# A change to a kernel

A Trainium2 kernel in raw Bass. Each change is traced through the code before it is run; then its result is given, and at the end why.

## The inputs

From the reference program:

~~~python
D_MODEL = 1024
BATCH = 1
SEQ = 2048
DEPTH = 1
ATTN_HEADS = 8
KV_HEADS = 2
Q_PER_KV = ATTN_HEADS // KV_HEADS
HEAD_DIM = 64
D_ATTN = ATTN_HEADS * HEAD_DIM
D_KV = KV_HEADS * HEAD_DIM
WINDOW = 128
BLOCK = 128
NUM_BUCKETS = 32
MAX_DISTANCE = 128
D_SSM = 512
SSM_GROUP = 16
N_SSM_GROUPS = D_SSM // SSM_GROUP
SSM_STATE = 64
N_DIRS = 2
N_BRANCHES = 2
EPS = 1e-6
NEG_INF = -1e30
D_IN = D_ATTN + 2 * D_KV + D_ATTN + 2 * D_SSM + N_BRANCHES * D_MODEL
SPLITS = (D_ATTN,
          D_ATTN + D_KV,
          D_ATTN + 2 * D_KV,
          2 * D_ATTN + 2 * D_KV,
          2 * D_ATTN + 2 * D_KV + D_SSM,
          2 * D_ATTN + 2 * D_KV + 2 * D_SSM)
D_MIX = D_MODEL
ATTN_HEADS_2 = 4
QK_NOPE_DIM = 128
QK_ROPE_DIM = 64
QK_HEAD_DIM = QK_NOPE_DIM + QK_ROPE_DIM
V_HEAD_DIM = 128
ATTN_WIDTH = ATTN_HEADS_2 * V_HEAD_DIM
Q_LORA_RANK = 256
KV_LORA_RANK = 128
ROPE_THETA = 10000.0
Q_BLOCK = 128
LRU_WIDTH = D_MIX - ATTN_WIDTH
LRU_HEADS = 4
CONV_WIDTH = 4
LRU_C = 8.0
def setup_inputs(seed=0):
    out = dict(first_inputs(seed))
    for name, value in second_inputs(seed + 1).items():
        if name != "x":
            out[name + "_2"] = value
    return out
def setup_inputs(seed=0):
    import zlib
    import numpy as np
    out = dict(_drawn_inputs(seed))
    spreads = {}
    factors = {'norm_gain': 5.748,
     'b_gate': 8.0,
     'attn_sink': 8.0,
     'ssm_a_re': 64.0,
     'ssm_a_im': 2.793,
     'ssm_log_dt': 2.903,
     'ssm_b_re': 3.746,
     'ssm_b_im': 3.616,
     'ssm_c_re': 3.399,
     'ssm_c_im': 3.391,
     'b_glu': 8.0,
     'norm1_g_2': 3.147,
     'q_a_norm_2': 7.001,
     'kv_a_norm_2': 4.613,
     'q_norm_2': 8.0,
     'k_norm_2': 8.0,
     'lru_ba_2': 28.549,
     'lru_bx_2': 20.953,
     'attn_out_norm_2': 11.848,
     'lru_out_norm_2': 11.089,
     'b_router_group_2': 17.292,
     'b_router_expert_2': 20.927,
     'conv_b_2': 2.756,
     'norm2_g_2': 4.729}
    for name, (base, spread) in spreads.items():
        noise = np.random.default_rng([zlib.crc32(name.encode()), seed]).standard_normal(out[name].shape)
        drawn = base * np.exp(spread * noise) if base else spread * noise
        out[name] = __import__('jax').numpy.asarray(drawn.astype(out[name].dtype))
    for name, factor in factors.items():
        out[name] = (out[name] * factor).astype(out[name].dtype)
    return out
~~~

## The kernel

This version passes the check below. Parts that the changes do not touch are left out, as marked.

~~~python
from contextlib import ExitStack
import numpy as np
import concourse.bass as bass
from concourse import mybir
F32 = mybir.dt.float32
I32 = mybir.dt.int32
U32 = mybir.dt.uint32
ALU = mybir.AluOpType
ACT = mybir.ActivationFunctionType
AX = mybir.AxisListType
ADD, SUB, MUL, MAX, MIN = ALU.add, ALU.subtract, ALU.mult, ALU.max, ALU.min
S, D, EPS = 2048, 1024, 1e-6
NT = S // 128
# ... lines 14 to 18 left out
class Queues:
# ... lines 20 to 30 left out
    def do(self, e, f, *waits):
        self.count[e] += 1
        self.items[e].append((waits, f, e, 1))
        return (e, self.count[e])
    def dma(self, e, key, out, in_, *waits):
        self.sem(key)
        self.count[key] += 16
        self.items[e].append((waits, lambda q: q.dma_start(out, in_), key, 16))
        return (key, self.count[key])
    def dmaf(self, e, key, f, *waits):
        self.sem(key)
        self.count[key] += 16
        self.items[e].append((waits, f, key, 16))
        return (key, self.count[key])
    def last(self, e):
        return (e, self.count[e])
    def emit(self, e, eng):
        seen = {}
        def wait(w):
# ... lines 50 to 56 left out
            if v > seen.get(k, 0):
                eng.wait_ge(self.sems[k], v)
# ... lines 59 to 65 left out
def build(nc, T, out):
    ctx = ExitStack()
    with ctx:
        Q = Queues(nc, ctx)
        arena = ctx.enter_context(nc.sbuf_tensor("arena", [128, 207 * 256], F32))
        pst = ctx.enter_context(nc.psum_tensor("pst", [128, 8, 512], F32))
        def reg(kb, *shape):
            o = int(round(kb * 256))
            n = 1
            for x in shape:
                n *= x
            assert o + n <= 207 * 256, (kb, shape)
            v = arena[:, o:o + n]
            if len(shape) == 2:
                v = v.rearrange("p (a b) -> p a b", a=shape[0])
            if len(shape) == 3:
                v = v.rearrange("p (a b c) -> p a b c", a=shape[0], b=shape[1])
            return v
# ... lines 84 to 86 left out
        zad = dram("zad", [NT, 128, 512])
        zsd = dram("zsd", [4, 128, S])
        sgd = dram("sgd", [16, 128, S])
        lrd = dram("lrd", [4, 128, S])
# ... lines 91 to 93 left out
        def pe(f, *w):
            return Q.do("pe", f, *w)
        def ve(f, *w):
            return Q.do("ve", f, *w)
        def ac(f, *w):
            return Q.do("ac", f, *w)
        def po(f, *w):
            return Q.do("po", f, *w)
        def vs(f, *w):
            return Q.do("ve", f, Q.last("ve"), *w)
        def ps(f, *w):
            return Q.do("po", f, Q.last("po"), *w)
        def bank(i, n=512):
            return pst[:, i, 0:n]
        fr = [None] * 8
        def mm(o, pairs, *w):
            def f(t):
                for i, (l, r) in enumerate(pairs):
                    x = t.matmul(o, l, r, start=(i == 0), stop=(i == len(pairs) - 1))
                return x
            return pe(f, *w)
        def trs(pairs, *w):
            def f(t):
                for o, i in pairs:
                    x = t.transpose(o, i, ident[0:i.shape[0], 0:i.shape[0]])
                return x
            return pe(f, *w)
        flip = [0]
        def evac(o, i, *w, scale=None, bias=None, eng=None):
            flip[0] += 1
            e = eng or ("ac" if flip[0] % 2 else "ve")
            if e == "ac":
                if scale is None and bias is None:
                    return ac(lambda q: q.activation(o, i, ACT.Copy), *w)
                return ac(lambda q: q.activation(o, i, ACT.Identity, bias=0.0 if bias is None else bias,
                                                 scale=1.0 if scale is None else scale), *w)
            if scale is None and bias is None:
                return ve(lambda q: q.tensor_copy(o, i), *w)
            if bias is None:
                return ve(lambda q: q.tensor_scalar(o, i, scale, None, MUL), *w)
            return ve(lambda q: q.tensor_scalar(o, i, 1.0 if scale is None else scale, bias, MUL, ADD), *w)
        def tt(o, a, b, op, *w):
            return vs(lambda q: q.tensor_tensor(o, a, b, op), *w)
        def ts(o, a, s1, s2, o1, o2, *w):
            return vs(lambda q: q.tensor_scalar(o, a, s1, s2, o1, o2), *w)
        def stt(o, a, s, b, o1, o2, *w):
            return vs(lambda q: q.scalar_tensor_tensor(out=o, in0=a, scalar=s, in1=b, op0=o1, op1=o2), *w)
        def square_sum(junk, i, acc, *w):
            return ac(lambda q: q.activation(junk, i, ACT.Square, accum_out=acc), *w)
        SM = 192
        ident = reg(SM, 128)
        ones = reg(SM + 0.5, 128)
        tri = reg(SM + 1, 128)
        fgains = reg(SM + 1.5, 64)
        modc = reg(SM + 1.75, 32)
        small = reg(SM + 2, 512)
        gate1 = reg(SM + 4, 1024)
        gate2 = reg(SM + 8, 1024)
        cols = reg(SM + 12, 256)
# ... lines 153 to 155 left out
        t_ones = po(lambda q: q.memset(ones, 1.0))
# ... lines 157 to 160 left out
        t_fg = Q.dma("sp", "fg", fgains, T["fgains"])
# ... lines 162 to 172 left out
        WS = [reg(128, 4096), reg(144, 4096)]
        wf = [None, None]
        wn = [0]
        def wload(src, *w):
            i = wn[0] % 2
            wn[0] += 1
            n = src.shape[1]
            t = Q.dma("sp", f"w{i}", WS[i][:, 0:n], src, wf[i], *w)
            return i, WS[i][:, 0:n], t
        hT = reg(0, 8, S)
# ... lines 183 to 191 left out
        for j in range(4):
# ... lines 193 to 198 left out
            for k in range(8):
# ... lines 200 to 202 left out
                fr[b] = evac(hT[:, k, j * 512:(j + 1) * 512], bank(b), t, t_fg, scale=fgains[:, k:k + 1])
        t_h = [Q.last("ac"), Q.last("ve")]
# ... lines 205 to 208 left out
        wi, w, tw = wload(T["w_u"])
        w3 = w.rearrange("p (k n) -> p k n", k=8)
        for hf in range(2):
            for s in range(8):
                b = 4 + (s % 4)
                t = mm(bank(b), [(hT[:, k, hf * 1024 + s:hf * 1024 + 1024:8], w3[:, k, :]) for k in range(8)],
                       tw, t_h, fr[b])
                fr[b] = evac(Ust[:, hf, :, s * 16:s * 16 + 16], bank(b).rearrange("p (g c) -> p g c", g=32), t,
                             eng="ac")
        wf[wi] = t
        tu = [Q.last("ac")]
        for g in range(0, G, 2):
            b = (g // 2) % 4
            t = trs([(bank(b)[:, (2 * u + hf) * 128:(2 * u + hf + 1) * 128],
                      Ust[:, hf, g + u, :]) for u in range(2) for hf in range(2)], tu, fr[b])
# ... lines 224 to 229 stand in the diff
        dcol = reg(168.875, 32)
        coef = reg(169, 2, 64)
        Uj = reg(169.5, 2, 8, 64)
# ... lines 233 to 238 left out
        def exph(x, em, ex, a, b, c, *w):
            ts(a, x, 1.4426950408889634, None, MUL, ALU.bypass, *w)
            ts(a, a, -126.0, 127.0, MAX, MIN)
            ts(a, a, MAGIC, None, ADD, ALU.bypass)
            ts(a, a, MAGIC, None, SUB, ALU.bypass)
            stt(b, a, -0.693359375, x, MUL, ADD)
            stt(b, a, 2.12194440e-4, b, MUL, ADD)
            ts(c, b, 1.0 / 40320, None, MUL, ALU.bypass)
            for k in (5040, 720, 120, 24, 6, 2, 1):
                stt(c, c, 1.0 / k, b, ADD, MUL)
# ... lines 249 to 251 left out
            ts(a, a, -1.0, None, ADD, ALU.bypass)
# ... lines 253 to 268 left out
        ta = ac(lambda q: q.activation(sh, s2, ACT.Sin, scale=0.5), t)
        ta = ac(lambda q: q.activation(sq, s2, ACT.Sin, scale=0.25), t)
# ... lines 271 to 308 left out
        for j in range(11):
# ... lines 310 to 316 left out
            if j < 10:
                tt(s3, co, so, MUL)
                tt(s1, so, so, MUL)
# ... lines 320 to 410 stand in the diff
            return ps(lambda q: q.tensor_tensor(o, a, b, op), *w)
        pwd = dram("pwd", [G, 128, 864])
        rotd = dram("rotd", [G, 128, 1024])
# ... lines 414 to 423 left out
        for q4 in range(8):
            c8_ = slice(8 * q4, 8 * q4 + 8)
            tbc = Q.dma("sp", "bc", BC.rearrange("p a b c -> p (a b c)"), T["bc"][q4], fB, t_prm)
            B1, B2, C1, C2 = (BC[:, k, :, :] for k in range(4))
            ts(B2, B2, sgn[:, 1:2], None, MUL, ALU.bypass, tbc, t_sg)
            ts(C1, C1, sgn[:, 0:1], None, MUL, ALU.bypass)
            ts(C2, C2, -1.0, None, MUL, ALU.bypass)
# ... lines 431 to 465 left out
            dst = pwd[4 * q4:4 * q4 + 4]
# ... lines 467 to 473 left out
        t_prep = [Q.last("ve"), fB]
# ... lines 475 to 498 left out
        t_rotall = [rotations(), Q.last("po")]
# ... lines 500 to 507 left out
        def s5():
# ... lines 509 to 526 left out
            def first(g):
                i = g % 2
                BA, CA, _ = views(g)
                def f(t):
                    for s in range(8):
                        t.matmul(bank(0)[:, 16 * s:128], Bpad[i][:, 0, 112 - 16 * s:240 - 16 * s],
                                 CA[:, 0, 0:128 - 16 * s], start=(s == 0), stop=False)
                    for s in range(8):
                        x = t.matmul(bank(0)[:, 0:16 * (s + 1)], Bpad[i][:, 1, 112 - 16 * s:240 - 16 * s],
                                     CA[:, 1, 128 - 16 * s:144], start=False, stop=(s == 7))
                    return x
# ... lines 538 to 547 left out
            def states(g):
# ... lines 549 to 553 left out
                    def f(t, d=d, u_=u_):
                        t.matmul(bank(2 + d)[:, 0:256], BPT[i][:, d, 0:128], u_, start=True, stop=True)
                        return t.matmul(bank(2 + d)[:, 256:512], BPT[i][:, d, 128:256], u_, start=True, stop=True)
# ... lines 557 to 567 left out
                for d in range(2):
                    for r in range(2):
                        o = Gs[:, r, 0, 1:257] if d == 0 else Gs[:, r, 1, 255::-1]
                        t = ve(lambda q, o=o, d=d, r=r: q.tensor_tensor(o, Wst[d], e[:, r, d, :], MUL), x[d],
                               t_y[g - 1], t_z)
                fR_[i] = t
                return t
            def outp(g, t_g):
                i = g % 2
                _, CA, QA = views(g)
                def f(t):
                    for h in range(2):
                        o = bank(4)[:, h * 128:(h + 1) * 128]
                        t.matmul(o, Ug[:, g, h * 128:(h + 1) * 128], Ms[i], start=True, stop=False)
                        for d, lo in ((0, 16), (1, 0)):
                            for r, A_ in enumerate((CA, QA)):
                                x = t.matmul(o, Gs[:, r, d, h * 128 + d:h * 128 + d + 128], A_[:, d, lo:lo + 128],
                                             start=False, stop=(d == 1 and r == 1))
                    return x
                t_y[g] = pe(f, t_ms[g], t_g, fr[4])
                fP_[i] = t_y[g]
# ... lines 589 to 595 stand in the diff
            yield
            for g in range(G):
                t_g = states(g)
                yield
                if g + 1 < G:
                    first(g + 1)
                yield
                yield
                outp(g, t_g)
                if g + 2 < G:
# ... lines 606 to 622 stand in the diff
        tg = None
        for h in range(2):
            for s in range(0, 8, 2):
                tg = ac(lambda q, h=h, s=s: q.activation(Yst[:, h, s:s + 2, :], Yst[:, h, s:s + 2, :],
                                                         ACT.Gelu_apprx_tanh), t_s5)
        for h in range(2):
            for m in range(4):
                for s in range(0, 8, 4):
# ... lines 631 to 633 left out
                    dst = yT[:, m, h * 1024:(h + 1) * 1024].rearrange("p (n t) -> p t n", t=8)[:, s:s + 4, :]
                    fr[b] = evac(dst, bank(b).rearrange("p (t n) -> p t n", t=4), t, t_s5)
        t_yt = [Q.last("ac"), Q.last("ve"), Q.last("pe")]
        bgl = cols[:, 80:88]
        t_bl = Q.dma("sp", "bgl", bgl[:, 0:4], T["b_gluc"])
        t_blh = vs(lambda q: q.tensor_scalar(bgl[:, 0:4], bgl[:, 0:4], 0.5, None, MUL), t_bl)
        wi, w, tw = wload(T["w_glu"])
        w3 = w.rearrange("p (k n) -> p k n", k=4)
        n = 0
        for m in range(4):
            for u in range(4):
                b = 4 + u
                us = slice(u * 512, (u + 1) * 512)
# ... lines 647 to 650 left out
                fr[b] = t = ac(lambda q, o=o, b=b, m=m: q.activation(o, bank(b), ACT.Tanh, scale=0.5,
                                                                     bias=bgl[:, m:m + 1]), t, t_blh, t_yt)
# ... lines 653 to 656 left out
        wf[wi] = Q.last("pe")
# ... lines 658 to 662 left out
        wi, w, tw = wload(T["w_q"])
        w3 = w.rearrange("p (k n) -> p k n", k=8)
# ... lines 665 to 670 left out
        wf[wi] = Q.last("pe")
        wi, w, tw = wload(T["w_kv"])
        w3 = w.rearrange("p (k n) -> p k n", k=8)
# ... lines 674 to 677 left out
        for j in range(4):
# ... lines 679 to 683 left out
            fr[b] = evac(V[:, 4 * j:4 * j + 4, :].rearrange("p a b -> p (a b)"), bank(b), t, t_glu)
        wf[wi] = Q.last("pe")
        t_qkv = [Q.last("ac"), Q.last("ve"), Q.last("pe")]
        oh = reg(188, 512)
        tab = reg(190, 8)
        nsk = cols[:, 88:96]
        brow = reg(185.5, 512)[0:8, :]
        bias = reg(144, 8, 384)
        t1 = Q.dma("sp", "oh", oh[0:33, :], T["onehot"], t_glu)
        t2 = Q.dma("sp", "tab", tab[0:32, :], T["rel"], t_glu)
        t3 = Q.dma("sp", "nsk", nsk, T["sink"])
        t = vs(lambda q: q.memset(tab[32:33, :], -BIG), t_glu)
        t_sk = vs(lambda q: q.tensor_scalar(nsk, nsk, -1.0, None, MUL), t3)
        t = mm(bank(3)[0:8, :], [(tab[0:33, :], oh[0:33, :])], t1, t2, t, fr[3])
        fr[3] = t = ac(lambda q: q.activation(brow, bank(3)[0:8, :], ACT.Copy, scale=-1.0), t)
# ... lines 699 to 701 left out
        src = bass.AP(tensor=bd.tensor, offset=0, ap=[[1, 128], [512, 8], [1, 384]])
        t_bR = Q.dma("sp", "bias", biasR, src, t, wf[0], wf[1])
        t = po(lambda q: q.memset(rid, 0.0), fr[3])
        t_rid = po(lambda q: q.affine_select(out=rid, in_=rid, compare_op=ALU.not_equal, fill=1.0, base=-127,
                                             pattern=[[1, 128]], channel_multiplier=1), t)
        for h in range(8):
# ... lines 708 to 713 stand in the diff
        Ob = [reg(183.5, 512), reg(185.5, 512)]
        Zb = [reg(188, 512), reg(190, 512)]
        mx = cols[:, 96:112]
        rs = cols[:, 112:128]
        es = cols[:, 128:144]
        jobs = [(n, h) for n in range(NT) for h in range(8)]
        kr = lambda n: (max(0, n - 1), min(NT, n + 2))
# ... lines 721 to 723 left out
        def a_score(i):
# ... lines 725 to 730 left out
            rows = slice(kv * 64, kv * 64 + 64)
            t = pe(lambda q: q.matmul(o, qT[rows, tile, n * 128:(n + 1) * 128], kT[rows, k0 * 128:k1 * 128],
                                      start=True, stop=True), t_qkv, fr[b])
# ... lines 734 to 736 left out
            fr[b] = t = ve(lambda q: q.tensor_tensor_reduce(p, o, bias[:, h, c0:c0 + nk], 1.0, nsk[:, h:h + 1], ADD,
# ... lines 738 to 752 left out
        def a_pv(i):
# ... lines 754 to 757 left out
            fPT[i % 2] = tO[n] = mm(bank(ob)[:, h * 64:(h + 1) * 64],
                                    [(PT[i % 2][:, u * 128:(u + 1) * 128], V[:, k0 + u, kv * 64:kv * 64 + 64])
                                     for u in range(k1 - k0)], tPT[i], fr[ob] if h == 0 else None)
        def a_scale(n):
# ... lines 762 to 765 left out
            t2 = ve(lambda q: q.tensor_tensor(e8, mx[:, a:a + 8], nsk, SUB), tsm[i])
            t2 = ac(lambda q: q.activation(e8, e8, ACT.Exp), t2)
            tt(e8, e8, rs[:, a:a + 8], ADD, t2)
# ... lines 769 to 774 left out
        def a_finish(n):
            o = Ob[n % 2]
# ... lines 777 to 782 stand in the diff
            if 0 <= i - 2 < len(jobs):
                a_transpose(i - 2)
            if 0 <= i - 3 < len(jobs):
                a_pv(i - 3)
            if i >= 11 and (i - 11) % 8 == 0:
# ... lines 788 to 799 stand in the diff
        fs = [t_mod, t_mod]
        m1, m2 = reg(152, 512), reg(154, 512)
        BW = [reg(128, 8, 128), reg(132, 8, 128)]
        fw_ = [None, None]
        for d in range(8):
            tw = Q.dma("sp", f"w{d % 2}", BW[d % 2].rearrange("p a b -> p (a b)"), T["w_br"][d], wf[0], wf[1], fw_[d % 2])
            ta = Q.dma("sp", f"sga{d % 2}", sga[d % 2], sgd[d], t_sgd[4 * d:4 * d + 4], fs[d % 2], wf[0], wf[1])
            tb = Q.dma("sp", f"sgb{d % 2}", sgs[d % 2], sgd[8 + d], t_sgd[4 * (8 + d):4 * (8 + d) + 4], fs[d % 2])
            for u in range(4):
                b, b2 = 2 * u, 2 * u + 1
                us = slice(u * 512, (u + 1) * 512)
                t = mm(bank(b), [(BW[d % 2][:, k, :], attnT[:, k, us]) for k in range(4)], tw, t_at, fr[b])
                t2 = mm(bank(b2), [(BW[d % 2][:, 4 + k, :], ssmT[:, k, us]) for k in range(4)], t_ssm, fr[b2])
                fr[b] = ve(lambda q, b=b, d=d, us=us: q.tensor_tensor(m1, bank(b), sga[d % 2][:, us], MUL), t, ta,
                           Q.last("ve"))
                fr[b2] = ve(lambda q, b2=b2, d=d, us=us: q.tensor_tensor(m2, bank(b2), sgs[d % 2][:, us], MUL), t2, tb)
                fs[d % 2] = tt(mgT(d)[:, us], m1, m2, ADD)
            fw_[d % 2] = t2
# ... lines 818 to 839 left out
        for i in range(NT):
            t = ve(lambda q, i=i: q.scalar_tensor_tensor(out=x1t(i), in0=x1t(i), scalar=rin[:, i:i + 1], in1=fgb,
                                                         op0=MUL, op1=MUL), t, t_fgb)
            t_x2.append(Q.dma("sp", f"x2s{i}", x2d[i], x1t(i), t))
            tq = square_sum(pst[:, 6:8, :], x1t(i), cols[:, 144 + i:145 + i], t, fr[6], fr[7], Q.last("ac"))
            fr[6] = fr[7] = tq
        rin2 = cols[:, 160:176]
        t_r2 = rsqrt(rin2, cols[:, 144:160], 1.0 / D, 16, tq)
        h1 = [reg(32, 4, S), reg(96, 4, S)]
        h1T = lambda k: h1[k // 4][:, k % 4, :]
        def norm_transposed(src, tsrc, rcol, t_r, dst, gc, sc, t_free):
            for j in range(4):
                for i in range(4 * j, 4 * j + 4):
                    t = ve(lambda q, i=i: q.tensor_scalar(src(i), src(i), rcol[:, i:i + 1], None, MUL), t_r, tsrc[i])
                for k in range(8):
                    b = k % 4
                    t2 = trs([(bank(b)[:, u * 128:(u + 1) * 128], src(4 * j + u)[:, k * 128:(k + 1) * 128])
                              for u in range(4)], t, fr[b])
                    fr[b] = evac(dst(k)[:, j * 512:(j + 1) * 512], bank(b), t2, t_free, t_mod,
                                 scale=modc[:, gc + k:gc + k + 1], bias=modc[:, sc + k:sc + k + 1])
# ... lines 860 to 867 stand in the diff
        lw = reg(184.25, 2, 4, 128)
        t1 = Q.dma("sp", "pos", pI, T["posb"], t_h1)
        t2 = Q.dma("sp", "lp", lp[:, :, 0:8], T["lrup"], t_h1)
        t3 = Q.dma("sp", "lw", lw.rearrange("p a b c -> p (a b c)"), T["lruw"], t_h1)
        vs(lambda q: q.tensor_copy(iz, pI), t1)
        ts(nz, iz, 0.0, None, ALU.not_equal, ALU.bypass)
        ts(iz, iz, 0.0, None, ALU.is_equal, ALU.bypass)
        lam, c8 = lp[:, :, 7], lp[:, :, 8]
        q9, q10 = lp[:, :, 9], lp[:, :, 10]
        ts(q9, lam, -1.0, None, MUL, ALU.bypass, t2)
        t = tt(q10, q9, lam, MIN)
        t = ac(lambda q: q.activation(q10, q10, ACT.Exp), t)
        ts(lp[:, :, 11], q10, 2.0, None, ADD, ALU.bypass, t)
        vs(lambda q: q.reciprocal(lp[:, :, 11], lp[:, :, 11]))
        tt(q10, q10, lp[:, :, 11], MUL)
        tt(lp[:, :, 11], q10, q10, MUL)
        z2, acc = lp[:, :, 11], lp[:, :, 12]
        ts(acc, z2, 1.0 / 15, None, MUL, ALU.bypass)
        for k in (13, 11, 9, 7, 5, 3):
            stt(acc, acc, 1.0 / k, z2, ADD, MUL)
        stt(acc, acc, 1.0, q10, ADD, MUL)
        ts(q9, q9, 0.0, None, MAX, ALU.bypass)
# ... lines 890 to 950 stand in the diff
        t_l = [Q.last("ac"), Q.last("ve"), Q.last("pe"), t_lr]
        LAT = reg(0, 16, 384)
        KR = reg(28, 16, 64)
        qlT = reg(64, 2, S)
# ... lines 955 to 961 stand in the diff
            t = mm(bank(b)[:, 0:448], [(h1T(k)[:, i * 128:(i + 1) * 128], w3[:, k, :]) for k in range(8)], tw, t_h1, fr[b])
            ve(lambda q, i=i, b=b: q.tensor_copy(LAT[:, i, :], bank(b)[:, 0:384]), t, t_l)
# ... lines 964 to 967 left out
        wf[wi] = Q.last("pe")
        rsqrt(lr_[:, 0, :], ls[:, 0, :], 1.0 / 256, 16, fr[6])
        t = rsqrt(lr_[:, 1, :], ls[:, 1, :], 1.0 / 128, 16)
        for j in range(4):
            for i in range(4 * j, 4 * j + 4):
                ve(lambda q, i=i: q.tensor_scalar(LAT[:, i, 0:256], LAT[:, i, 0:256], lr_[:, 0, i:i + 1], None, MUL), t)
                t2 = ve(lambda q, i=i: q.tensor_scalar(LAT[:, i, 256:384], LAT[:, i, 256:384], lr_[:, 1, i:i + 1],
                                                       None, MUL), t)
            for m in range(3):
                b = m
                t3 = trs([(bank(b)[:, u * 128:(u + 1) * 128], LAT[:, 4 * j + u, m * 128:(m + 1) * 128])
                          for u in range(4)], t2, fr[b])
                dst = qlT[:, m, :] if m < 2 else kvT
                fr[b] = evac(dst[:, j * 512:(j + 1) * 512], bank(b), t3, t_l, scale=fgains[:, 16 + m:17 + m])
# ... lines 982 to 989 left out
        t1 = Q.dma("sp", "ivf", reg(174, 192), T["rope"], t_lt)
        t2 = Q.dma("sp", "psi", posi, T["posc"], t_lt)
# ... lines 992 to 1057 left out
        for i in range(0, NT, 2):
# ... lines 1059 to 1068 left out
            tkn = ve(lambda q: q.tensor_tensor(kt, kt, bc(r10[:, 8:16], 2, [128, 8, 128]), MUL), t)
# ... lines 1070 to 1133 left out
            def f(q):
                for c0 in range(0, nk, 512):
                    c1 = min(nk, c0 + 512)
                    o = bank(b0 + c0 // 512)[:, 0:c1 - c0]
                    q.matmul(o, qn[:, h, tk_], kn[:, h, c0:c1], start=True, stop=False)
                    x = q.matmul(o, qr[half, h // 2, tk_], kr_[half, h // 2, c0:c1], start=False, stop=True)
                return x
# ... lines 1141 to 1166 left out
            def f(q):
                for j in js:
                    x = q.matmul(o, pt[:, (j - j0) * 128:(j - j0 + 1) * 128], V2[:, j, h * 128:(h + 1) * 128],
                                 start=(j == 0), stop=(j == i))
                return x
# ... lines 1172 to 1272 left out
        gi = reg(4, 16, 8)
# ... lines 1274 to 1341 left out
        def f(q):
            q.matmul(bank(6), tri, both.rearrange("p a b -> p (a b)"), start=True, stop=False)
            q.matmul(bank(6), ones, cum[:, 0:16, :].rearrange("p a b -> p (a b)"), start=False, stop=True)
            return q.matmul(bank(7)[:, 0:32], ones, cum[:, 16, :], start=True, stop=True)
        t = pe(f, t, t_tri, fr[6], fr[7])
        fr[7] = vs(lambda q: q.tensor_copy(cnt, bank(7)[:, 0:32]), t)
# ... lines 1348 to 1354 left out
        fr[6] = tt(pre, bank(6).rearrange("p (a b) -> p a b", a=16), bc(pst_, 1, [128, 16, 32]), ADD)
# ... lines 1356 to 1363 left out
        fr[7] = t_be = vs(lambda q: q.tensor_copy(bE[0:1, :], bank(7)[0:1, 0:64]), t)
# ... lines 1365 to 1372 left out
        fr[7] = t_id2 = vs(lambda q: q.tensor_copy(idT, bank(7)[:, 0:64]), t)
        WX = [reg(64, 6144), reg(128, 6144), reg(0, 6144)]
# ... lines 1375 to 1384 left out
            def f(q):
                v = q.value_load(bE[0:1, b:b + 1], min_val=0, max_val=31)
                return q.dma_start(WX[b % 3], T["w_exp"][bass.ds(v, 1), :, :].rearrange("a p n -> p (a n)"))
# ... lines 1388 to 1411 left out
        def e_down(b):
# ... lines 1413 to 1416 left out
            w3 = WX[b % 3][:, 4096:6144].rearrange("p (k n) -> p k n", k=2)
            for c in range(2):
                pb = 5 + c
                t2 = mm(bank(pb), [(hTt[b % 2][:, k, :], w3[:, k, c * 512:(c + 1) * 512]) for k in range(2)], t, fr[pb])
# ... lines 1421 to 1446 left out
        for i in range(NT):
            a, b_ = y1[i % 2], y2[i % 2]
# ... lines 1449 to 1451 left out
            tg2 = Q.dmaf("po", f"yb{i % 2}", lambda q, i=i, b_=b_: q.indirect_dma_start(
                out=b_, out_offset=None, in_=yd, in_offset=bass.IndirectOffsetOnAxis(ap=posu[:, 1, i:i + 1], axis=0)),
                t_y_all, fy[i % 2])
            ts(a, a, w12[:, 0, i:i + 1], None, MUL, ALU.bypass, tg1, t_pos)
            stt(a, b_, w12[:, 1, i:i + 1], a, MUL, ADD, tg2)
            tt(a, a, gate2, MUL)
# ... lines 1458 to 1461 left out
        Q.items["sp"].append(((dones,), lambda q: q.nop(), None, 0))
        block = ctx.enter_context(nc.Block())
        @block.tensor
        def _(e):
            Q.emit("pe", e)
        @block.vector
        def _(e):
            Q.emit("ve", e)
        @block.scalar
        def _(e):
            Q.emit("ac", e)
        @block.gpsimd
        def _(e):
            Q.emit("po", e)
# ... lines 1476 to 1482 stand in the diff
        k_norm_2, conv_w_2, conv_b_2, lru_wa_2, lru_ba_2, lru_wx_2, lru_bx_2, lru_lambda_2, attn_out_norm_2,
        lru_out_norm_2, w_out_2, norm2_g_2, w_router_group_2, b_router_group_2, w_router_expert_2,
        b_router_expert_2, w_gate_2, w_up_2, w_down_2):
# ... lines 1486 to 1499 left out
    o["w_za"] = tile(w[:, 768:1280])[0]
    o["w_u"] = tile(w[:, 1280:1792])[0]
    o["w_zg"] = tile(w[:, 1792:4352], 512)
    o["b_gatec"] = col(b_gate[0])
# ... lines 1504 to 1533 left out
    o["w_ada"] = tile(w_ada_2[0], 512)
# ... lines 1535 to 1543 left out
    o["w_lat"] = tile(w[:, 0:448])[0]
    xl = w[:, 448:960].reshape(D, 4, 128)
    gl = w[:, 960:1472].reshape(D, 4, 128)
    o["w_lx"] = tile(np.concatenate([xl, gl], 2).reshape(D, 1024), 256)
# ... lines 1548 to 1568 left out
def kernel(**inputs):
# ... lines 1570 to 1573 left out
    T = {k[3:]: nc.dram_tensor(k, v.shape, mybir.dt.from_np(v.dtype), kind="ExternalInput").ap()
# ... lines 1575 to 1579 left out
~~~

## The check

Each version is built for the chip and then run in the instruction-level simulator with its race detector on. The run must end, and the outputs must be finite and agree with the reference within bounds. A version can fail by a data race, a semaphore race, a deadlock, NaN or inf, wrong values, a read of memory that it has not written, or a refusal by the build. The simulator fills memory that was never written with NaN and refuses most reads of bytes that still belong to an earlier tile.

## Change 1, to the kernel above

~~~diff
--- before.py
+++ after.py
@@ -224,6 +224,10 @@
             fr[b] = evac(Ug[:, g:g + 2, :].rearrange("p a b -> p (a b)"), bank(b), t, eng="ac")
         t_ug = [Q.last("ac")]
         t_utr = t
+        bgc = cols[:, 64:80]
+        t_bg = Q.dma("sp", "bgc", bgc, T["b_gatec"])
+        t_fg = vs(lambda q: q.tensor_scalar(fgains[:, 19:20], fgains[:, 19:20], -(192.0 ** -0.5), None, MUL), t_fg, t_h)
+        t_bgh = vs(lambda q: q.tensor_scalar(bgc, bgc, 0.5, None, MUL), t_bg)
         al = reg(160, 2, 64, 9)
         r8 = reg(168.5, 64)
         sgn = reg(168.75, 4)
@@ -320,91 +324,64 @@
                 ts(cu, s1, -2.0, 1.0, MUL, ADD)
                 ts(su, s3, 2.0, None, MUL, ALU.bypass)
         t_prm = Q.last("ve")
-        ccol = reg(180, 16)
-        cb = reg(180.5, 8, 128)
-        def modulation(t_free):
-            tc_ = Q.dma("sp", "c", ccol[:, 0:8], T["c"], t_free)
-            t = ac(lambda q: q.activation(ccol[:, 8:16], ccol[:, 0:8], ACT.Tanh, scale=0.5), tc_)
-            ts(ccol[:, 8:16], ccol[:, 8:16], 0.5, 0.5, MUL, ADD, t)
-            t = tt(ccol[:, 0:8], ccol[:, 0:8], ccol[:, 8:16], MUL)
-            for k in range(8):
-                t2 = ve(lambda q, k=k: q.tensor_scalar(cb[:, k, :], ones, ccol[:, k:k + 1], None, MUL), t, t_ones)
-            tb1 = Q.dma("sp", "bm", modc[:, 0:32], T["b_mod"], t_free)
-            tb2 = Q.dma("sp", "bg", gate1, T["b_gate1"], t_free)
-            tb3 = Q.dma("sp", "bg2", gate2, T["b_gate2"], t_free)
-            for c in range(12):
-                wi, w, tw = wload(T["w_ada"][c])
-                w3 = w.rearrange("p (k n) -> p k n", k=8)
-                b = 4 + (c % 4)
-                if c // 2 in (2, 5):
-                    g_ = gate1 if c // 2 == 2 else gate2
-                    gs = g_[:, (c % 2) * 512:(c % 2) * 512 + 512]
-                    t = mm(bank(b), [(cb[:, k, :], w3[:, k, :]) for k in range(8)], tw, t2, fr[b])
-                    fr[b] = tt(gs, bank(b), gs, ADD, t, tb2, tb3)
-                else:
-                    o = {0: 0, 1: 8, 3: 16, 4: 24}[c // 2] + (c % 2) * 4
-                    def f(tn_, w3=w3, b=b):
-                        for m in range(4):
-                            for k in range(8):
-                                x = tn_.matmul(bank(b)[:, m:m + 1], w3[:, k, m * 128:(m + 1) * 128],
-                                               ccol[:, k:k + 1], start=(k == 0), stop=(k == 7))
-                        return x
-                    t = pe(f, tw, t2, fr[b])
-                    fr[b] = tt(modc[:, o:o + 4], bank(b)[:, 0:4], modc[:, o:o + 4], ADD, t, tb1)
-                wf[wi] = t
-                yield
-            ts(modc[:, 8:16], modc[:, 8:16], 1.0, None, ADD, ALU.bypass)
-            tt(modc[:, 8:16], modc[:, 8:16], fgains[:, 8:16], MUL, t_fg)
-            ts(modc[:, 24:32], modc[:, 24:32], 1.0, None, ADD, ALU.bypass)
-            tt(modc[:, 24:32], modc[:, 24:32], fgains[:, 29:37], MUL, t_fg)
-        stg = [reg(164.5, 512), reg(166.5, 512)]
-        sf = [None, None]
-        bgc = cols[:, 64:80]
-        t_bg = Q.dma("sp", "bgc", bgc, T["b_gatec"])
+        sf = [t_utr] * 4
         t_za, t_zs, t_sgd = [], [], []
+        parts = ["g0", "g1", "g2", "g3", "zs", "za"]
+        wsrc = {"za": T["w_za"], "zs": T["w_zg"][0], "g0": T["w_zg"][1], "g1": T["w_zg"][2], "g2": T["w_zg"][3],
+                "g3": T["w_zg"][4]}
+        loaded = {}
+        state = {"late": None}
+        def project_load(k, e="sp"):
+            i = wn[0] % 2
+            wn[0] += 1
+            loaded[k] = (i, WS[i].rearrange("p (k n) -> p k n", k=8),
+                         Q.dma(e, f"w{i}" if e == "sp" else "wac", WS[i], wsrc[parts[k]], wf[i]))
         def projections():
             n = 0
-            wi, w, tw = wload(T["w_za"])
-            w3 = w.rearrange("p (k n) -> p k n", k=8)
-            for i in range(NT):
-                b = 5 + n % 3
-                t = mm(bank(b), [(hT[:, k, i * 128:(i + 1) * 128], w3[:, k, :]) for k in range(8)], tw, t_h, fr[b])
-                o = stg[n % 2]
-                t = ac(lambda q, o=o, b=b: q.activation(o, bank(b), ACT.Tanh, scale=0.5), t, sf[n % 2])
-                t = vs(lambda q, o=o: q.tensor_scalar(o, o, 0.5, 0.5, MUL, ADD), t)
-                fr[b] = t = tt(o, o, bank(b), MUL)
-                sf[n % 2] = Q.dma("sp", f"sg{n % 2}", zad[i], o, t)
-                t_za.append(sf[n % 2])
-                n += 1
-                yield
-            wf[wi] = Q.last("pe")
-            for c in range(5):
-                wi, w, tw = wload(T["w_zg"][c])
-                w3 = w.rearrange("p (k n) -> p k n", k=8)
-                for m in range(4):
-                    for u in range(4):
-                        b = 5 + n % 3
-                        t = mm(bank(b), [(w3[:, k, m * 128:(m + 1) * 128], hT[:, k, u * 512:(u + 1) * 512])
-                                         for k in range(8)], tw, t_h, fr[b])
-                        o = stg[n % 2]
-                        if c == 0:
-                            t = ac(lambda q, o=o, b=b: q.activation(o, bank(b), ACT.Tanh, scale=0.5), t, sf[n % 2])
-                            vs(lambda q, o=o: q.tensor_scalar(o, o, 0.5, 0.5, MUL, ADD), t)
-                            fr[b] = t = tt(o, o, bank(b), MUL)
-                            dst = zsd[m][:, u * 512:(u + 1) * 512]
+            for k, part in enumerate(parts):
+                wi, w3, tw = loaded[k]
+                for j in range(16):
+                    m, u = j // 4, j % 4
+                    b = 5 + n % 3
+                    if part == "za":
+                        pairs = [(hT[:, c, j * 128:(j + 1) * 128], w3[:, c, :]) for c in range(8)]
+                    else:
+                        pairs = [(w3[:, c, m * 128:(m + 1) * 128], hT[:, c, u * 512:(u + 1) * 512]) for c in range(8)]
+                    t = mm(bank(b), pairs, tw, t_h, fr[b])
+                    early = n < PRE2
+                    q_ = n % 4 if early else n % 2
+                    o = reg(64 + 2 * q_, 512) if early else reg(164.5 + 2 * q_, 512)
+                    tf = sf[q_] if early else [sf[q_], state["late"]]
+                    if part[0] == "z":
+                        t = ac(lambda q, o=o, b=b: q.activation(o, bank(b), ACT.Tanh, scale=0.5), t, tf)
+                        vs(lambda q, o=o: q.tensor_scalar(o, o, 0.5, 0.5, MUL, ADD), t)
+                        fr[b] = t = tt(o, o, bank(b), MUL)
+                        dst = zad[j] if part == "za" else zsd[m][:, u * 512:(u + 1) * 512]
+                    else:
+                        gi = int(part[1]) * 4 + m
+                        fr[b] = t = ac(lambda q, o=o, b=b, gi=gi: q.activation(
+                            o, bank(b), ACT.Tanh, scale=0.5, bias=bgc[:, gi:gi + 1]), t, tf, t_bgh)
+                        if early:
+                            t = ac(lambda q, o=o: q.activation(o, o, ACT.Copy, scale=0.5, bias=0.5), t)
                         else:
-                            gi = (c - 1) * 4 + m
-                            fr[b] = t = ac(lambda q, o=o, b=b, gi=gi: q.activation(
-                                o, bank(b), ACT.Tanh, scale=0.5, bias=bgc[:, gi:gi + 1]), t, sf[n % 2], t_bgh)
                             t = ve(lambda q, o=o: q.tensor_scalar(o, o, 0.5, 0.5, MUL, ADD), t)
-                            dst = sgd[gi][:, u * 512:(u + 1) * 512]
-                        sf[n % 2] = Q.dma("sp", f"sg{n % 2}", dst, o, t)
-                        (t_zs if c == 0 else t_sgd).append(sf[n % 2])
-                        n += 1
-                        yield
-                wf[wi] = Q.last("pe")
-        t_fg = vs(lambda q: q.tensor_scalar(fgains[:, 19:20], fgains[:, 19:20], -(192.0 ** -0.5), None, MUL), t_fg)
-        t_bgh = vs(lambda q: q.tensor_scalar(bgc, bgc, 0.5, None, MUL), t_bg)
+                        dst = sgd[gi][:, u * 512:(u + 1) * 512]
+                    if early:
+                        sf[q_] = Q.dma("ac", f"pg{q_}", dst, o, t)
+                    else:
+                        sf[q_] = Q.dma("sp", f"sg{q_}", dst, o, t)
+                    {"za": t_za, "zs": t_zs}.get(part, t_sgd).append(sf[q_])
+                    n += 1
+                    if j == 1 and 2 <= k + 1 < len(parts):
+                        project_load(k + 1, "ac" if early else "sp")
+                    if j == 15:
+                        wf[wi] = Q.last("pe")
+                    yield
+        project_load(0)
+        project_load(1)
+        b_ = projections()
+        for _ in range(PRE):
+            next(b_)
         def bc(a, dim, shape):
             return a.unsqueeze(dim).to_broadcast(shape)
         def ptt(o, a, b, op, *w):
@@ -589,7 +566,7 @@
                 o = Yst[:, :, :, g * 16:g * 16 + 16]
                 src = bank(4)[:, 0:256].rearrange("p (h t c) -> p h t c", h=2, t=8)
                 for h in range(2):
-                    fr[4] = ac(lambda q, h=h: q.activation(o[:, h, :, :], src[:, h, :, :], ACT.Copy), t_y[g], t_utr)
+                    fr[4] = ac(lambda q, h=h: q.activation(o[:, h, :, :], src[:, h, :, :], ACT.Copy), t_y[g], sf_early)
             load(0)
             load(1)
             first(0)
@@ -606,17 +583,20 @@
                     load(g + 2)
                 yield
             s5.done = [fr[4], t_y[G - 1]]
-        b_ = projections()
-        for _ in range(PRE):
+        for _ in range(PRE, PRE2):
             next(b_)
+        sf_early = list(sf)
+        sf[0] = sf[1] = None
+        state["late"] = [t_prep, t_rotall]
         acc_ = 0.0
         for _ in s5():
-            acc_ += (116 - PRE) / 129
+            acc_ += (16 * len(parts) - PRE2) / 129
             while acc_ >= 1:
                 next(b_, None)
                 acc_ -= 1
         for _ in b_:
             pass
+        stg = [reg(164.5, 512), reg(166.5, 512)]
         t_s5 = s5.done
         yT = reg(96, 4, S)
         ssmT = reg(64, 4, S)
@@ -708,6 +688,46 @@
             t = mm(bank(h % 3)[:, 0:384], [(rid, biasR[:, h, :])], t_bR, t_rid, fr[h % 3])
             fr[h % 3] = evac(bias[:, h, :], bank(h % 3)[:, 0:384], t, wf[0], wf[1], eng="ac")
         t_bias = [fr[0], fr[1], fr[2], t]
+        ccol = reg(132.5, 16)
+        cb = reg(128, 8, 128)
+        MW = [reg(32, 4096), reg(48, 4096)]
+        def modulation(t_free):
+            tmw = [Q.dma("sp", f"mw{c}", MW[c], T["w_ada"][c], t_free) for c in range(2)]
+            tc_ = Q.dma("sp", "c", ccol[:, 0:8], T["c"], t_free)
+            t = ac(lambda q: q.activation(ccol[:, 8:16], ccol[:, 0:8], ACT.Tanh, scale=0.5), tc_)
+            ts(ccol[:, 8:16], ccol[:, 8:16], 0.5, 0.5, MUL, ADD, t)
+            t = tt(ccol[:, 0:8], ccol[:, 0:8], ccol[:, 8:16], MUL)
+            for k in range(8):
+                t2 = ve(lambda q, k=k: q.tensor_scalar(cb[:, k, :], ones, ccol[:, k:k + 1], None, MUL), t, t_ones)
+            tb1 = Q.dma("sp", "bm", modc[:, 0:32], T["b_mod"], t_free)
+            tb2 = Q.dma("sp", "bg", gate1, T["b_gate1"], t_free)
+            tb3 = Q.dma("sp", "bg2", gate2, T["b_gate2"], t_free)
+            for c in range(12):
+                w3 = MW[c % 2].rearrange("p (k n) -> p k n", k=8)
+                tw = tmw[c]
+                b = 7
+                if c // 2 in (2, 5):
+                    g_ = gate1 if c // 2 == 2 else gate2
+                    gs = g_[:, (c % 2) * 512:(c % 2) * 512 + 512]
+                    t = mm(bank(b), [(cb[:, k, :], w3[:, k, :]) for k in range(8)], tw, t2, fr[b])
+                    fr[b] = tt(gs, bank(b), gs, ADD, t, tb2, tb3)
+                else:
+                    o = {0: 0, 1: 8, 3: 16, 4: 24}[c // 2] + (c % 2) * 4
+                    def f(tn_, w3=w3, b=b):
+                        for m in range(4):
+                            for k in range(8):
+                                x = tn_.matmul(bank(b)[:, m:m + 1], w3[:, k, m * 128:(m + 1) * 128],
+                                               ccol[:, k:k + 1], start=(k == 0), stop=(k == 7))
+                        return x
+                    t = pe(f, tw, t2, fr[b])
+                    fr[b] = tt(modc[:, o:o + 4], bank(b)[:, 0:4], modc[:, o:o + 4], ADD, t, tb1)
+                if c + 2 < 12:
+                    tmw.append(Q.dma("sp", f"mw{c % 2}", MW[c % 2], T["w_ada"][c + 2], t))
+                yield
+            ts(modc[:, 8:16], modc[:, 8:16], 1.0, None, ADD, ALU.bypass)
+            tt(modc[:, 8:16], modc[:, 8:16], fgains[:, 8:16], MUL, t_fg)
+            ts(modc[:, 24:32], modc[:, 24:32], 1.0, None, ADD, ALU.bypass)
+            tt(modc[:, 24:32], modc[:, 24:32], fgains[:, 29:37], MUL, t_fg)
         attnT = reg(0, 4, S)
         Pb = [reg(176 + 1.5 * i, 384) for i in range(3)]
         PT = [reg(180.5 + 1.5 * i, 384) for i in range(2)]
@@ -777,6 +797,7 @@
             t = fo[n % 2] = trs([(bank(7)[:, u * 128:(u + 1) * 128], o[:, u * 128:(u + 1) * 128]) for u in range(4)],
                                 tO[n], fr[7])
             fr[7] = evac(attnT[:, :, n * 128:(n + 1) * 128], bank(7).rearrange("p (a b) -> p a b", a=4), t)
+        mod_ = modulation([t_bias, t_qkv])
         for i in range(len(jobs) + 6):
             if i < len(jobs):
                 a_score(i)
@@ -788,12 +809,14 @@
                 a_scale((i - 11) // 8)
             if i >= 13 and (i - 13) % 8 == 0:
                 a_finish((i - 13) // 8)
+            if i % 8 == 1:
+                next(mod_, None)
+        for _ in mod_:
+            pass
         t_at = [Q.last("ac"), Q.last("ve"), Q.last("pe")]
         wf[0] = wf[1] = t_at
         mg = [reg(32, 4, S), reg(96, 4, S)]
         mgT = lambda d: mg[d // 4][:, d % 4, :]
-        for _ in modulation(t_at):
-            pass
         t_mod = Q.last("ve")
         sga = [reg(160, S), reg(176, S)]
         sgs = [reg(168, S), reg(184, S)]
@@ -860,8 +883,9 @@
         norm_transposed(x1t, t_x2, rin2, t_r2, h1T, 8, 0, t_wo)
         t_h1 = [Q.last("ac"), Q.last("ve"), Q.last("pe")]
         wf[0] = wf[1] = t_h1
-        SL = [reg(0, S), reg(8, S), reg(16, S), reg(24, S), reg(73, S), reg(81, S)]
-        xl = reg(64, 2056)
+        xc, rr, ii, mu, aa = reg(0, S), reg(8, S), reg(16, S), reg(80.25, S), reg(152, S)
+        xls = [reg(64, 2056), reg(72.0625, 2056)]
+        gls = [reg(24, S), reg(136, S)]
         nz, iz = reg(160, S), reg(168, S)
         pI = reg(176, S).bitcast(I32)
         lp = reg(184, 4, 16)
@@ -890,61 +914,98 @@
         stt(c8, acc, 2.0, q9, MUL, ADD)
         ts(c8, c8, -4.0, None, MUL, ALU.bypass)
         t_lp = ts(lp[:, :, 5:7], lp[:, :, 5:7], 0.5, None, MUL, ALU.bypass)
-        t_z = vs(lambda q: q.memset(xl[:, 0:3], 0.0), t_h1)
+        for xl in xls:
+            t_z = vs(lambda q, xl=xl: q.memset(xl[:, 0:3], 0.0), t_h1)
         t_lr = []
-        tfl = [None, None]
         lsq = cols[:, 176:240]
-        fxl = None
-        for hd in range(4):
-            xc, rr, ii, gl, mu, aa = SL
-            wi, w, tw = wload(T["w_lx"][hd])
+        fxl, fgl, txl, tgl, tcv, tgt, frr = [None] * 2, [None] * 2, {}, {}, {}, {}, [None]
+        wl, tsq = {}, {}
+        def l_load(hd):
+            wl[hd] = wload(T["w_lx"][hd])
+        def l_project(hd, u):
+            wi, w, tw = wl[hd]
             w3 = w.rearrange("p (k n) -> p k n", k=8)
+            xl, gl = xls[hd % 2], gls[hd % 2]
+            us = slice(u * 512, (u + 1) * 512)
+            b = 2 * (u % 2)
+            t = mm(bank(b), [(w3[:, k, 0:128], h1T(k)[:, us]) for k in range(8)], tw, t_h1, fr[b])
+            fr[b] = txl[hd] = evac(xl[:, 3 + u * 512:515 + u * 512], bank(b), t, t_z, fxl[hd % 2], eng="ac")
+            t = mm(bank(b + 1), [(w3[:, k, 128:256], h1T(k)[:, us]) for k in range(8)], tw, fr[b + 1])
+            fr[b + 1] = tgl[hd] = ac(lambda q: q.activation(gl[:, us], bank(b + 1), ACT.Gelu_apprx_tanh), t,
+                                     fgl[hd % 2])
+            if u == 3:
+                wf[wi] = t
+        def l_conv(hd):
+            xl = xls[hd % 2]
+            p = lambda c: lp[:, hd, c:c + 1]
+            t = ts(xc, xl[:, 0:S], p(0), p(4), MUL, ADD, txl[hd], t_lp)
+            for c in range(1, 4):
+                t = stt(xc, xl[:, c:c + S], p(c), xc, MUL, ADD)
+            fxl[hd % 2] = tcv[hd] = t
+        def l_gates(hd):
             for u in range(4):
                 us = slice(u * 512, (u + 1) * 512)
-                t = mm(bank(u), [(w3[:, k, 0:128], h1T(k)[:, us]) for k in range(8)], tw, t_h1, fr[u])
-                fr[u] = tx_ = evac(xl[:, 3 + u * 512:515 + u * 512], bank(u), t, t_z, fxl, eng="ac")
-                t = mm(bank(4 + u), [(w3[:, k, 128:256], h1T(k)[:, us]) for k in range(8)], tw, fr[4 + u])
-                fr[4 + u] = tg_ = ac(lambda q, u=u, us=us: q.activation(gl[:, us], bank(4 + u), ACT.Gelu_apprx_tanh),
-                                     t, tfl, Q.last("ve"))
-            wf[wi] = t
-            p = lambda c, hd=hd: lp[:, hd, c:c + 1]
-            ts(xc, xl[:, 0:S], p(0), p(4), MUL, ADD, tx_, t_lp)
-            for c in range(1, 4):
-                t = stt(xc, xl[:, c:c + S], p(c), xc, MUL, ADD)
-            fxl = t
-            for u in range(4):
-                us = slice(u * 512, (u + 1) * 512)
-                t1 = mm(bank(u), [(lw[:, 0, hd, :], xc[:, us])], t, t3, fr[u])
-                t2 = mm(bank(4 + u), [(lw[:, 1, hd, :], xc[:, us])], fr[4 + u])
-                fr[u] = ac(lambda q, u=u, us=us, p=p: q.activation(rr[:, us], bank(u), ACT.Tanh, scale=0.5, bias=p(5)), t1)
-                fr[4 + u] = ac(lambda q, u=u, us=us, p=p: q.activation(ii[:, us], bank(4 + u), ACT.Tanh, scale=0.5,
-                                                                  bias=p(6)), t2)
+                b = 4 + 2 * (u % 2)
+                t1 = mm(bank(b), [(lw[:, 0, hd, :], xc[:, us])], tcv[hd], t3, fr[b])
+                t2 = mm(bank(b + 1), [(lw[:, 1, hd, :], xc[:, us])], fr[b + 1])
+                fr[b] = ac(lambda q, us=us, b=b: q.activation(rr[:, us], bank(b), ACT.Tanh, scale=0.5,
+                                                              bias=lp[:, hd, 5:6]), t1, frr, t_h1)
+                fr[b + 1] = ac(lambda q, us=us, b=b: q.activation(ii[:, us], bank(b + 1), ACT.Tanh, scale=0.5,
+                                                                  bias=lp[:, hd, 6:7]), t2, tcv[hd])
+        def l_decay(hd):
             t = Q.last("ac")
-            t = vs(lambda q, p=p: q.tensor_scalar(rr, rr, 1.0, p(8), ADD, MUL), t)
+            t = vs(lambda q: q.tensor_scalar(rr, rr, 1.0, lp[:, hd, 8:9], ADD, MUL), t)
             ta = ac(lambda q: q.activation(aa, rr, ACT.Exp), t)
-            tb = ac(lambda q: q.activation(rr, rr, ACT.Tanh), t)
+            tb = ac(lambda q: q.activation(rr, rr, ACT.Tanh), t, ta)
             tt(mu, aa, aa, MUL, ta)
             stt(mu, mu, 1.0, rr, ADD, MUL, tb)
             t = ts(mu, mu, -1.0, 0.0, MUL, MAX)
-            t = ac(lambda q: q.activation(mu, mu, ACT.Sqrt), t)
             stt(ii, ii, 1.0, xc, ADD, MUL)
             ts(ii, ii, 0.5, None, MUL, ALU.bypass)
+            tt(aa, aa, nz, MUL)
+            return ac(lambda q: q.activation(mu, mu, ACT.Sqrt), t)
+        def l_scan(hd, t):
+            gl = gls[hd % 2]
             tt(mu, mu, iz, MAX, t)
             tt(ii, ii, mu, MUL)
-            tt(aa, aa, nz, MUL)
             vs(lambda q: q.tensor_tensor_scan(xc, aa, ii, 0.0, MUL, ADD))
-            t = tt(gl, gl, xc, MUL, tg_)
-            tfl = [Q.dma("sp", "lrs", lrd[hd], gl, t)]
-            t_lr.append(tfl[0])
-            tsq = ac(lambda q: q.activation(rr, gl, ACT.Square), t)
-            def f(q, hd=hd):
+            t = tt(gl, gl, xc, MUL, tgl[hd])
+            t_lr.append(Q.dma("sp", f"lrs{hd % 2}", lrd[hd], gl, t))
+            tsq[hd] = ac(lambda q: q.activation(rr, gl, ACT.Square), t)
+            fgl[hd % 2] = [t_lr[hd], tsq[hd]]
+        def l_sums(hd):
+            def f(q):
                 for i in range(NT):
                     x = q.matmul(bank(0)[:, hd * 16 + i:hd * 16 + i + 1], rr[:, i * 128:(i + 1) * 128], ones[:, 0:1],
                                  start=True, stop=True)
                 return x
-            t = pe(f, tsq, fr[0])
-            fr[0] = vs(lambda q, hd=hd: q.tensor_copy(lsq[:, hd * 16:hd * 16 + 16], bank(0)[:, hd * 16:hd * 16 + 16]), t)
-            tfl = tfl + [t]
+            frr[0] = t = pe(f, tsq[hd], fr[0])
+            fr[0] = vs(lambda q: q.tensor_copy(lsq[:, hd * 16:hd * 16 + 16], bank(0)[:, hd * 16:hd * 16 + 16]), t)
+        l_load(0)
+        l_load(1)
+        for u in range(4):
+            l_project(0, u)
+        l_conv(0)
+        for hd in range(4):
+            nx = hd + 1 < 4
+            if nx:
+                l_project(hd + 1, 0)
+            if hd >= 1:
+                l_sums(hd - 1)
+            if nx:
+                l_project(hd + 1, 1)
+            l_gates(hd)
+            t_mu = l_decay(hd)
+            if nx:
+                l_project(hd + 1, 2)
+            l_scan(hd, t_mu)
+            if nx:
+                l_project(hd + 1, 3)
+                if hd + 2 < 4:
+                    l_load(hd + 2)
+                l_conv(hd + 1)
+        l_sums(3)
+        t = Q.last("ve")
         for hd in range(1, 4):
             t = tt(lsq[:, 0:16], lsq[:, 0:16], lsq[:, hd * 16:hd * 16 + 16], ADD)
         t_rl = rsqrt(lsq[:, 16:32], lsq[:, 0:16], 1.0 / 512, 16, t)
@@ -955,7 +1016,7 @@
         kvT = reg(80, S)
         ls = reg(190, 2, 16)
         lr_ = reg(190.25, 2, 16)
-        wi, w, tw = wload(T["w_lat"])
+        wi, w, tw = wload(T["w_lat"], t_l)
         w3 = w.rearrange("p (k n) -> p k n", k=8)
         for i in range(NT):
             b = i % 4
@@ -1476,7 +1537,7 @@
         @block.sync
         def _(e):
             Q.emit("sp", e)
-PRE = 40
+PRE, PRE2 = 64, 76
 def lay(x, norm_gain, w_in, b_gate, attn_sink, rel_bias_table, ssm_a_re, ssm_a_im, ssm_log_dt, ssm_b_re, ssm_b_im,
         ssm_c_re, ssm_c_im, ssm_d, w_glu, b_glu, w_branch_attn, w_branch_ssm, w_out, final_norm_gain, c_2,
         positions_2, w_ada_2, b_ada_2, norm1_g_2, w_in_2, q_a_norm_2, w_q_b_2, kv_a_norm_2, w_kv_b_2, q_norm_2,
~~~

### Trace

1. Hunks in order.
 a. `bgc` (cols 64:80), its DMA, `t_fg` and `t_bgh` move ahead of the parameter preparation.
 b. `modulation` leaves this place. `projections` is rebuilt: six parts, banks 5 to 7, staging at 64 to 72 KB (early) or 164.5 to 168.5 KB (late), weights through `project_load` (`w0`, `w1`, `wac`), stores on `pg0..3` or `sg0/1`. The first 64 tiles are emitted before preparation.
 c. The `Yst` evacuation waits on `sf_early` in place of `t_utr`.
 d. Tiles 64 to 75 run before `s5`, the last 20 within it; `stg` is redefined afterwards.
 e. `modulation` returns inside attention: `cb` 128, `ccol` 132.5, `MW` 32 to 64 KB, bank 7, `mw0/1`.
 f. The LRU loop is software-pipelined with two `xls` and two `gls`; `w_lat` waits on `t_l`; `PRE, PRE2 = 64, 76`.

2. Small columns. The `bgc` DMA had no wait before either, so moving it forward adds no freedom against its neighbours except queue position. `t_bgh` waits on `t_bg`; gate activations wait on `t_bgh`. `t_fg` is created after `hT` is scaled, with `t_h` added, and later readers wait on the new `t_fg`.

3. Weight slots. `w_u` takes index 0. `project_load(0)` takes slot 1, `(1)` slot 0, which waits on the last `w_u` matmul through `wf[0]`. Loads 2, 3, 4, 5 come at j == 1 of parts 1 to 4, n = 17, 33, 49, 65. All are below 76, so all four use `wac` on the scalar queue. Load 2 waits on `wf[1]`, set at j == 15 of part 0. Load 5 takes slot 0 and waits on part 3's end. Each `wf` is already set when read.

4. Can two `wac` transfers be in flight together, so that increments mix? The Trainium skill warns that one semaphore shared by two flying DMAs lets a wait pass early. Load 3 sits on the scalar queue after the activation of tile 33, which waits for its matmul. The tensor queue had to pass `tw` of load 2 at tile 32 first. So load 2 has reached 16 before load 3 is issued; loads 4 and 5 repeat this. One transfer at a time.

5. Early staging. Tile 0 writes slot 0 at 64 KB after `sf[0] = t_utr`; tile 4 waits on the `pg0` store of tile 0. Same slot, same semaphore, serial. The gate's second activation, `q.activation(o, o, ACT.Copy, scale=0.5, bias=0.5)`, rewrites `o` in place, waits on the tanh's count, and the store waits on it. Copy with an immediate scale already stands in the `brow` line, and the skill's formula takes an immediate bias too. `fr[b]` is the tanh, the bank's only reader in that branch. In the z branch `vs` and `tt` chain on the vector queue and `fr[b]` is the last read.

6. What else lives at 64 to 72 KB? Yst's writes wait on `sf_early`, a snapshot of all four slots after tile 75, hence on the last four stores; each older store was waited for by its slot's next user. `t_utr` is implied through them. Preparation scratch is declared in left-out lines; whether any of it lies there is not visible.

7. Late staging. For n = 76, q_ = 0: `sf[0]` was cleared to None, and `state["late"]` brings `t_prep` and `t_rotall`. `al` takes 1152 words, 160 to 164.5 KB, and `r8` begins at 168.5: the two slots fit exactly. Tile 78 waits on tile 76's `sg0` store. Token lists: `t_za` is filled by j, `t_zs` by 4m+u, `t_sgd` g0 to g3, 4·gi+u, which is how `t_sgd[4 * d:4 * d + 4]` indexes. `for _ in b_` drains the remainder.

8. Modulation's bytes. `MW` covers 32 to 64 KB, once `hT`; `t_qkv` includes the last projection matmul. `cb` and `ccol` at 128 to 132.6 KB are clear of `bias` at 144 to 156; any overlap with `biasR` is covered by `t_bias`, which holds the last bias matmul. `attnT` ends at 32. Pb, PT, Ob and Zb are above 176.

9. Could bank 7 be overwritten between an `a_finish` transpose and its evacuation? Both are emitted inside one `a_finish` call, and a modulation step is emitted whole: its matmul waits on `fr[7]`, its add sets `fr[7]`. Either order of the two users is serialised. The four column groups of a step each finish before the next start flag.

10. `tmw` starts with c = 0, 1; step c appends c+2 after its matmul token `t`, so `MW[c % 2]` is free and the earlier count was consumed. Steps come at i = 1, 9, ..., 89, the closing arithmetic at 97. `t_at` is taken after the drain, so `mg` at 32 KB and `BW` at 128 KB come after the last modulation matmul. Every added wait names an instruction emitted earlier, so no cycle arises.

11. LRU layout. `xls[0]` is 64 to 72.03125 KB, `xls[1]` 72.0625 to 80.09375, `mu` 80.25 to 88.25; h1 keeps 32 to 64 and 96 to 128. Does `gls[1]` at 136 or `aa` at 152 collide with WS? `w_lx` has 8·256 = 2048 columns, so loads fill 128 to 136 and 144 to 152 only. `w_lat` has 3584 and reaches beyond, which is why `wload(T["w_lat"], t_l)` matters: `t_l` holds all three engines and the stores in `t_lr`.

12. LRU order. Projection uses banks 0 to 3, gates 4 to 7, sums bank 0 with `fr[0]`, copied out at once. For hd = 1: `l_sums(0)` reads `rr` and sets `frr`; `l_gates(1)` waits on `frr` before writing `rr`. `ii` waits on `tcv[1]`, a vector token after `l_scan(0)`. `l_conv(1)` overwrites `xc` after the vector queue waited on the gate activations, hence on matmuls reading `xc`. `tb` waits on `ta`, which reads `rr`.

13. Buffer reuse: `xls[0]` for hd = 2 waits on `fxl[0]` from conv 0; `gls[0]` waits on store 0 and square 0, which also serialises `lrs0`. `l_load(2)` follows `l_project(1, 3)`, with `wf` from `l_project(0, 3)`. At hd = 3 only `l_sums(2)`, gates, decay and scan run, then `l_sums(3)`. Helper arguments are fixed per call, and `t3` still names the `lw` load.

14. Weighing: no printed line leaves a conflict open. The riskiest new access is early staging at 64 to 72 KB; `sf_early` closes it against `Yst`, `t_utr` against the transposed input, with hidden preparation scratch the remaining doubt. The forecast is a pass.

Verdict before the run: it passes the check (chance of passing: 73 in 100).

### Result

The version deadlocked.

~~~text
DeadlockException: Deadlock detected!
simulate(): machine quiescent with 41 timeline(s) still parked — deadlock:
  Core 0: PE waits for ACT, ACT waits for PE.
  Core 0: PE is stuck at I-5297 (Matmult, kernel.py:112): s_ac (Sem102) is 717 and must be >= 718. ACT I-18426 (Activation, 
~~~

## Trying a fix

PE is stuck at `kernel.py:112`, the matmul inside `mm`, wanting `s_ac` 718 while it is 717; the ACT line is cut. Likely 718 is the first `rr` tanh of `l_gates(0)`: `bank(4)` is taken again at u = 2, and that matmul waits on this tanh. The tanh gets `frr`, the list itself. `Q.do` stores waits, and `emit` reads them only after `build` has traced everything. By then `l_sums(3)` has made the last assignment to `frr[0]`, so head 0's tanh waits on the tensor count that ends head 3's sums, behind the stuck matmul. The change introduced this list. The wait has to carry the token current at the call: none for head 0, `l_sums(hd - 1)` afterwards. Passing `frr[0]` does that; other printed list waits are element reads, slices, fresh lists or already complete.

~~~diff
--- before.py
+++ after.py
@@ -950,5 +950,5 @@
                 t2 = mm(bank(b + 1), [(lw[:, 1, hd, :], xc[:, us])], fr[b + 1])
                 fr[b] = ac(lambda q, us=us, b=b: q.activation(rr[:, us], bank(b), ACT.Tanh, scale=0.5,
-                                                              bias=lp[:, hd, 5:6]), t1, frr, t_h1)
+                                                              bias=lp[:, hd, 5:6]), t1, frr[0], t_h1)
                 fr[b + 1] = ac(lambda q, us=us, b=b: q.activation(ii[:, us], bank(b + 1), ACT.Tanh, scale=0.5,
                                                                   bias=lp[:, hd, 6:7]), t2, tcv[hd])
~~~

`frr[0]` is evaluated when `l_gates` is called, so head 0 has no sums to wait for and each later head waits on the previous head's column sums, emitted earlier on the tensor queue. The cycle is gone, and `rr` is still kept until its readers finish. No bytes or counts move. The rest of the LRU pipeline and the `w_lat` load have never run to the end, so a hidden race there, perhaps in left-out lines, is the remaining risk. Chance of passing: 85 in 100.

The patched version passed the check.

The run confirms that the cycle is gone and that no second fault stood behind it in the simulator; the patched version was not run on a chip. It does not show which activation was count 718, which the try called likely. The patch cures the fault and adds no order, and the pipelining stays whole.

## Why change 1 failed

The rule comes from the code: `self.items[e].append((waits, f, e, 1))` keeps a list argument by reference, and its contents are read at emission, while an indexed element is a token fixed at the call. The lines of `emit` that unpack a wait are left out; that they read the list only then is inferred, and the patched run bears it out. Before the change, `tfl = [Q.dma(...)]` and `tfl = tfl + [t]` bound the name to new lists, so a stored wait kept its old contents.

A chip would hang too (not run): the unsatisfiable waits are in the emitted program, and the Trainium skill lists unsatisfiable semaphore waits among the usual causes of kernel hangs.

The trace in hindsight. Step 12 failed: "`l_sums(0)` reads `rr` and sets `frr`; `l_gates(1)` waits on `frr` before writing `rr`." It assumed that the list was read at the call. Step 10's "Every added wait names an instruction emitted earlier, so no cycle arises" rests on the same assumption and is false for this mutable argument. Step 13's "Helper arguments are fixed per call" is true of `hd` and `u`, but it does not cover the contents of the list.

Three printed places would have shown it: `frr` is set to `[None]`, `l_sums` mutates element 0, and `Q.do` appends `waits` as given. The neighbours differ: `fxl[hd % 2]` and `fgl[hd % 2]` are indexed at the call, and `sf_early = list(sf)` is a snapshot. Step 14's "no printed line leaves a conflict open" is false as well, and the step ranked the staging buffers as riskiest; the patched version keeps them and passes.

To carry over. In a builder that stores wait arguments and resolves them at emission, check each list passed as a wait for later mutation: an element changed in place afterwards changes the waits of instructions traced earlier. A later token put there can close a cycle, and a cleared element drops the wait.
